# A change to a kernel

A Trainium2 kernel in Tile for eight cores. Each change is traced through the code before it is run; then its result is given, and at the end why.

## The inputs

From the reference program:

~~~python
D_MODEL = 1024
BATCH = 1
SEQ = 128
DEPTH = 2
DEC_BATCH = 1
DEC_SEQ = 256
PAST_LEN = 128
GRID_W = 64
MIX_WIDTH = D_MODEL
A_WIDTH = MIX_WIDTH // 2
A_HEADS = 4
A_V_DIM = A_WIDTH // A_HEADS
A_QK_DIM = A_V_DIM // 2
B_WIDTH = MIX_WIDTH // 4
C_WIDTH = MIX_WIDTH - A_WIDTH - B_WIDTH
C_GROUPS = 4
C_GROUP_DIM = C_WIDTH // C_GROUPS
CHUNK = 128
CONV_W = 3
D_FF = 4 * D_MODEL
Q_BLOCK = 128
ROPE_BASE = 10000.0
ROPE_AXIS_DIM = A_QK_DIM // 2
IN_WIDTH = 3 * A_WIDTH + 3 * B_WIDTH + 2 * C_WIDTH
EPS = 1e-6
kernel_name = 'hybrid_diffattn_conv_chunkmlp_prefix_dit'
_drawn_inputs = setup_float32
def setup_float32(seed: int = 0) -> dict:
    key = jax.random.key(0)
    ks = jax.random.split(key, 24)
    n = lambda k, s, sc: jax.random.normal(k, s, jnp.float32) * sc
    return {
        'x_prompt': n(ks[0], (BATCH, SEQ, D_MODEL), 1.0),
        'x_sample': n(ks[1], (DEC_BATCH, DEC_SEQ, D_MODEL), 1.0),
        'cache_k': n(ks[2], (DEC_BATCH, DEPTH, PAST_LEN, A_HEADS, 2 * A_QK_DIM), 1.0),
        'cache_v': n(ks[3], (DEC_BATCH, DEPTH, PAST_LEN, A_HEADS, A_V_DIM), 1.0),
        'c': n(ks[4], (DEC_BATCH, D_MODEL), 1.0),
        'c_ctx': n(ks[5], (D_MODEL,), 1.0),
        'w_mod': n(ks[6], (DEPTH, D_MODEL, 6 * D_MODEL), 0.5 * D_MODEL ** -0.5),
        'b_mod': n(ks[7], (DEPTH, 6 * D_MODEL), 0.02),
        'norm_mix': 1.0 + n(ks[8], (DEPTH, D_MODEL), 0.02),
        'norm_mlp': 1.0 + n(ks[9], (DEPTH, D_MODEL), 0.02),
        'w_in': n(ks[10], (DEPTH, D_MODEL, IN_WIDTH), D_MODEL ** -0.5),
        'lam_q1': n(ks[11], (DEPTH, A_QK_DIM), 0.1),
        'lam_k1': n(ks[12], (DEPTH, A_QK_DIM), 0.1),
        'lam_q2': n(ks[13], (DEPTH, A_QK_DIM), 0.1),
        'lam_k2': n(ks[14], (DEPTH, A_QK_DIM), 0.1),
        'subln': 1.0 + n(ks[15], (DEPTH, A_V_DIM), 0.02),
        'conv_w': n(ks[16], (DEPTH, CONV_W, B_WIDTH), CONV_W ** -0.5),
        'conv_b': n(ks[17], (DEPTH, B_WIDTH), 0.02),
        'w_s': n(ks[18], (DEPTH, C_GROUPS, CHUNK, CHUNK), CHUNK ** -0.5),
        'b_s': 1.0 + n(ks[19], (DEPTH, C_GROUPS, CHUNK), 0.02),
        'w_out': n(ks[20], (DEPTH, MIX_WIDTH, D_MODEL), MIX_WIDTH ** -0.5),
        'w_up': n(ks[21], (DEPTH, D_MODEL, D_FF), D_MODEL ** -0.5),
        'w_down': n(ks[22], (DEPTH, D_FF, D_MODEL), D_FF ** -0.5),
        'norm_final': 1.0 + n(ks[23], (D_MODEL,), 0.02),
    }
def setup_float32(seed=0):
    import zlib
    import numpy as np
    out = dict(_drawn_inputs(seed))
    spreads = {}
    factors = {'norm_mix': 2.843,
     'norm_mlp': 4.576,
     'lam_q1': 6.32,
     'lam_k1': 6.1,
     'lam_q2': 7.442,
     'lam_k2': 8.0,
     'subln': 64.0,
     'conv_b': 24.869,
     'b_s': 25.344,
     'norm_final': 8.447,
     'cache_k': 8.0,
     'cache_v': 8.0}
    for name, (base, spread) in spreads.items():
        noise = np.random.default_rng([zlib.crc32(name.encode()), seed]).standard_normal(out[name].shape)
        drawn = base * np.exp(spread * noise) if base else spread * noise
        out[name] = __import__('jax').numpy.asarray(drawn.astype(out[name].dtype))
    for name, factor in factors.items():
        out[name] = (out[name] * factor).astype(out[name].dtype)
    return out
def setup_inputs():
    return {k: jnp.asarray(v).astype(jnp.bfloat16) for k, v in setup_float32(0).items()}
~~~

## The kernel

This version passes the check below. Parts that the changes do not touch are left out, as marked.

~~~python
import heapq
import math
from contextlib import ExitStack
import ml_dtypes
import numpy as np
from concourse import bass, mybir
BF = mybir.dt.bfloat16
F32 = mybir.dt.float32
AF = mybir.ActivationFunctionType
OP = mybir.AluOpType
AX = mybir.AxisListType
ET = mybir.EngineType
G = [list(range(8))]
D = 1024
EPS = 1e-6
OFF = -200.0
def input_shard_spec():
    ax = ("core_a", "core_b", "hbm")
    return {
        "x_prompt": (None, None, ax),
        "x_sample": (None, None, ax),
        "w_out": (None, None, ax),
        "w_up": (None, None, ax),
        "w_down": (None, ax, None),
        "norm_mix": (None, ax),
        "norm_mlp": (None, ax),
        "norm_final": (ax,),
    }
def _tables():
# ... lines 30 to 58 left out
    return ident.astype(ml_dtypes.bfloat16), bf, f, small
def kernel(tc, ins, outs):
    with ExitStack() as es:
        _body(tc, tc.nc, ins, outs, es)
def _body(tc, nc, ins, outs, es):
    lam_init = [0.8 - 0.6 * math.exp(-0.3 * d) for d in range(2)]
    cst = es.enter_context(tc.sbuf_pool(name="cst", bufs=1))
    wts = es.enter_context(tc.sbuf_pool(name="wts", bufs=1))
    per = es.enter_context(tc.sbuf_pool(name="per", bufs=1))
    tmp = es.enter_context(tc.sbuf_pool(name="tmp", bufs=1))
    psp = es.enter_context(tc.psum_pool(name="psp", bufs=8))
    es.enter_context(tc.manual_schedule(engines={ET.PE, ET.Activation, ET.DVE, ET.SP}))
    def psum(shape, name, dt=F32):
        return psp.tile(shape, dt, name=name, tag="ps")
    last = [None]
    def mm(out, lhsT, rhs, start=True, stop=True):
        last[0] = nc.tensor.matmul(out, lhsT, rhs, start=start, stop=stop)
    def tr(out, in_, idn):
        last[0] = nc.tensor.transpose(out, in_, idn)
# ... lines 78 to 83 left out
    rowsA = cst.tile([20, 128], BF, name="rowsA")
    rowsB = cst.tile([23, 128], BF, name="rowsB")
    idt = cst.tile([128, 128], BF, name="idt")
    tab = cst.tile([128, 256], BF, name="tab")
    tabf = cst.tile([128, 640], F32, name="tabf")
    msk = cst.tile([128, 16], F32, name="msk")
# ... lines 90 to 93 left out
    xin = cst.tile([128, 3, 128], BF, name="xin")
    wmodA = wts.tile([128, 8, 256], BF, name="wmodA")
    wmodB = [wts.tile([128, 8, 512], BF, name="wmodB0"), wts.tile([128, 8, 768], BF, name="wmodB1")]
    win = [wts.tile([128, 3, 8, 128], BF, name=f"win{l}") for l in range(2)]
    wo = [wts.tile([128, 8, 128], BF, name=f"wo{l}") for l in range(2)]
    wup = [wts.tile([128, 8, 512], BF, name=f"wup{l}") for l in range(2)]
    wdn = [wts.tile([128, 4, 1024], BF, name=f"wdn{l}") for l in range(2)]
    wsn = cst.tile([128, 2, 2, 128], BF, name="wsn")
    bsr = cst.tile([2, 2, 128], BF, name="bsr")
    ck = cst.tile([128, 2, 128], BF, name="ck")
    cv = cst.tile([128, 2, 128], BF, name="cv")
    lamr = cst.tile([1, 4, 128], BF, name="lamr")
    nc.scalar.dma_start(out=rowsA[0:8, :], in_=ins["c_ctx"][:].rearrange("(k p) -> k p", p=128))
# ... lines 107 to 109 left out
    nc.scalar.dma_start(out=xin[:, 0, :], in_=ins["x_prompt"][0, :, :])
    nc.sync.dma_start(out=rowsA[18:20, :], in_=ins["norm_mix"][:, :])
    pid = nc.sync.partition_id()
    pv = nc.vector.partition_id()
    sel = (pv + 2) // 8 + pv // 4
    bview = ins["b_mod"]
    def brow(out, l, lo, w):
        nc.sync.dma_start(
            out=out.unsqueeze(1),
            in_=bview[l, lo : lo + 1024 * w].rearrange("(c a p) -> a c p", a=w, p=128)[:, bass.ds(pid, 1), :],
        )
# ... lines 121 to 129 left out
    for T in range(3):
        src = ins["w_in"][0].rearrange("(k p) (c j) -> p k c j", p=128, j=128)
# ... lines 132 to 153 left out
        src = ins["w_mod"][0, :, :].rearrange("(k p) (c j) -> p k c j", p=128, j=512)
# ... lines 155 to 200 left out
    def weights():
        for fn, dt in loads():
            d = fn()
            tc.add_manual_dep(
                d.ins, last[0].ins.name,
                mybir.DependencyInfo(mybir.DependencyClass.Sync, mybir.DependencyReason.DATA), reason="pace",
            )
            yield "X", dt, 0.25 * dt + 0.1
    ones = cst.tile([128, 128], BF, name="ones")
    onesf = cst.tile([8, 128], F32, name="onesf")
    epsc = cst.tile([128, 1], F32, name="epsc")
# ... lines 212 to 214 left out
    ubP = [per.tile([128, 130], BF, name=f"ubP{l}") for l in range(2)]
    ubS = [per.tile([128, 258], BF, name=f"ubS{l}") for l in range(2)]
# ... lines 217 to 220 left out
    colA = cst.tile([128, 20], F32, name="colA")
# ... lines 222 to 224 left out
    ex = cst.tile([128, 16], F32, name="ex")
    csil = cst.tile([128, 8, 4], BF, name="csil")
    csf = cst.tile([128, 16], F32, name="csf")
# ... lines 228 to 232 left out
    nc.vector.tensor_tensor(out=csf[:], in0=cc8, in1=ex[:], op=OP.mult)
    def hilo(dst, src, a):
        nc.vector.tensor_copy(dst[0], src)
        nc.vector.tensor_tensor(out=dst[1], in0=src, in1=dst[0], op=OP.subtract)
# ... lines 237 to 240 left out
    def add_pair(out, ps, bias):
        n = out.shape[1]
        lo = tmp.tile([128, 6, 2], F32, name="plo", bufs=2)
        nc.vector.tensor_copy(lo[:, 0:n, :], ps[:, :, 2:4])
        nc.vector.tensor_tensor(out=out, in0=ps[:, :, 0:2], in1=lo[:, 0:n, :], op=OP.add)
        if bias is not None:
            nc.vector.tensor_tensor(out=out, in0=out, in1=bias.unsqueeze(2).to_broadcast([128, n, 2]), op=OP.add)
# ... lines 248 to 251 left out
    modA = cst.tile([128, 2, 2], F32, name="modA")
    add_pair(modA[:], pmA[:], colA[:, 16:18])
    wpsum = psum([128, 512], "warm")
    def warm(n):
        for _ in range(n):
            mm(wpsum[:, 0:128], ident, ident)
    def gather(stream, dst, src):
        with tc.collective(replica_groups=G, shared_outs=[dst], sems=1, stream=stream) as cc:
            i0 = cc.remote_dma_broadcast_einops(dst, src, remote_sem=cc.sems[0], repeat="R p f -> S p R f")
            cc.wait_inc(cc.sems[0], i0, acquire=[dst])
    modgA = cst.tile([128, 8, 4], F32, name="modgA")
    gather("mv", modgA[:], modA[:].rearrange("p a b -> p (a b)"))
    vA = modgA[:].rearrange("p r (j m) -> p (r j) m", m=2).rearrange("p (s q) m -> p s q m", q=8)
    def sumsq(t, x):
        sq = tmp.tile([128, 128], BF, name=f"sq{t}", bufs=1)
        nc.scalar.activation(sq[:], x, AF.Square)
        pss = psum([1, 128], "pss")
        mm(pss[:], ones[:, 0:1], sq[:])
        ssr = tmp.tile([1, 128], F32, name=f"ssr{t}", bufs=2)
        nc.scalar.activation(ssr[:], pss[:], AF.Copy)
        return ssr
    xres = [None] * 3
    xps = psum([128, 3, 128], "xps", BF)
    for t in range(3):
        tr(xps[:, t, :], xin[:, t, :], ident)
    x0 = per.tile([128, 3, 128], F32, name="x0")
# ... lines 278 to 281 left out
    ss0 = [sumsq(t, xres[t]) for t in range(3)]
    warm(26)
    A1 = [cst.tile([128, 2], F32, name=f"A1_{l}") for l in range(2)]
    A2 = [cst.tile([128, 2], F32, name=f"A2_{l}") for l in range(2)]
    nc.vector.tensor_scalar(
        out=A1[0][:].unsqueeze(1), in0=vA[:, 1, bass.ds(pv, 1), :], scalar1=1.0, scalar2=colA[:, 18:19],
        op0=OP.add, op1=OP.mult,
    )
    def gather_norm(t, pay, ssr, w, name, tag, bufs):
        xall = tmp.tile([128, 8, w], BF, name=name, tag=tag, bufs=bufs)
        ssall = tmp.tile([8, 128], F32, name=f"ssall{t}", bufs=2)
        with tc.collective(replica_groups=G, shared_outs=[xall[:], ssall[:]], sems=2, stream=f"s{t}") as cc:
            i0 = cc.remote_dma_broadcast_einops(xall[:], pay[:], remote_sem=cc.sems[0], repeat="R p f -> S p R f")
            i1 = cc.remote_dma_broadcast_einops(ssall[:], ssr[:], remote_sem=cc.sems[1], repeat="R p f -> S (R p) f")
            cc.wait_inc(cc.sems[0], i0, acquire=[xall[:]])
            cc.wait_inc(cc.sems[1], i1, acquire=[ssall[:]])
        return xall, ssall
    sall = {}
    for l in range(2):
        for kind in ("in", "up"):
            sall[l, kind] = cst.tile([128, 8, 4], BF, name=f"sall{l}{kind}")
    xa = [None] * 3
    for t in (1, 2, 0):
        m = min(t, 1)
        A = A1[0][:, m : m + 1]
        pay = tmp.tile([128, 256], BF, name=f"pay0_{t}")
        nc.vector.tensor_scalar(out=pay[:, 0:128], in0=xres[t], scalar1=A, scalar2=None, op0=OP.mult)
        nc.vector.scalar_tensor_tensor(
            out=pay[:, 128:256], in0=xres[t], scalar=A, in1=pay[:, 0:128], op0=OP.mult, op1=OP.subtract
        )
        xa[t] = gather_norm(t, pay, ss0[t], 256, f"xalw{t}", f"recv{t}", 1)
# ... lines 313 to 320 left out
    flags = set()
    def spawn(at, g):
        seq[0] += 1
        heapq.heappush(heap, (at, seq[0], g))
    cur = [0.0]
    def fork(g, delay=0.0):
        spawn(cur[0] + delay, g)
    def until(*f):
        while not all(x in flags for x in f):
            yield None
    def drive():
        while heap:
            r, _, g = heapq.heappop(heap)
            cur[0] = r
            try:
                y = next(g)
            except StopIteration:
                continue
            if y is None:
                assert heap, "no step can go on"
                spawn(heap[0][0] + 1e-3, g)
                continue
            e, d = y[0], y[1]
            lat = y[2] if len(y) > 2 else HOP
            st = max(clk[e], r) if e != "-" else r
            clk[e] = st + d
            print("STEP", e, round(st + d, 2), last[0].ins.name, len(y) > 3 and y[3])
            spawn(st + d + lat, g)
    HOP = 0.13
    NC = 0.068
    modv = [cst.tile([128, 6, 2], F32, name=f"modv{l}") for l in range(2)]
    gA2 = [cst.tile([128, 2], F32, name=f"gA2_{l}") for l in range(2)]
    gA1 = cst.tile([128, 2], F32, name="gA1")
    gfin = cst.tile([128, 2], F32, name="gfin")
    colB = cst.tile([128, 23], F32, name="colB")
    modp = [cst.tile([128, 4, 2], F32, name="modp0"), cst.tile([128, 6, 2], F32, name="modp1")]
    modg = [cst.tile([128, 8, 8], F32, name="modg0"), cst.tile([128, 8, 12], F32, name="modg1")]
    def mod_vectors(l):
        yield from until("colB")
        n, s0 = (4, 2) if l == 0 else (6, 0)
        pm = psum([128, 6, 4], "pmB")
        for j in range(n):
            for k in range(8):
                mm(pm[:, j, :], wmodB[l][:, k, j * 128 : j * 128 + 128], csil[:, k, :], start=(k == 0), stop=(k == 7))
        yield "PE", 0.25 * n
        b0 = 0 if l == 0 else 4
        add_pair(modp[l][:], pm[:, 0:n, :], colB[:, b0 : b0 + n])
        yield "V", 0.5
        gather("mv", modg[l][:], modp[l][:].rearrange("p a b -> p (a b)"))
        yield "X", 0.1, 1.6
        v = modg[l][:].rearrange("p r (j m) -> p (r j) m", m=2).rearrange("p (s q) m -> p s q m", q=8)
        nc.vector.tensor_copy(modv[l][:, s0:6, :].unsqueeze(2), v[:, :, bass.ds(pv, 1), :])
        if l == 1:
            hilo([sall[1, "in"][:, :, 0:2], sall[1, "in"][:, :, 2:4]], v[:, 0, :, :], 2)
        hilo([sall[l, "up"][:, :, 0:2], sall[l, "up"][:, :, 2:4]], v[:, 3 - s0, :, :], 2)
        nc.vector.tensor_scalar(
            out=A2[l][:], in0=modv[l][:, 4, :], scalar1=1.0, scalar2=colB[:, 10 + l : 11 + l], op0=OP.add, op1=OP.mult
        )
        nc.vector.tensor_tensor(out=gA2[l][:], in0=modv[l][:, 2, :], in1=A2[l][:], op=OP.mult)
        if l == 1:
            nc.vector.tensor_scalar(
                out=A1[1][:], in0=modv[1][:, 1, :], scalar1=1.0, scalar2=colA[:, 19:20], op0=OP.add, op1=OP.mult
            )
            nc.vector.tensor_tensor(out=gA1[:], in0=modv[0][:, 5, :], in1=A1[1][:], op=OP.mult)
            nc.vector.tensor_scalar(
                out=gfin[:], in0=modv[1][:, 5, :], scalar1=colB[:, 12:13], scalar2=None, op0=OP.mult
            )
        flags.add(("mod", l))
        yield "V", 0.8
    brows = {}
    def bias_rows(l, kind):
        if (l, kind) != (0, "in"):
            yield from until(("mod", l))
        n = 3 if kind == "in" else 4
        c0 = 0 if kind == "in" else 3
        pb = psum([128, 4, 4], "pb")
        for T in range(n):
            for k in range(8):
                w = win[l][:, T, k, :] if kind == "in" else wup[l][:, k, T * 128 : T * 128 + 128]
                mm(pb[:, T, :], w, sall[l, kind][:, k, :], start=(k == 0), stop=(k == 7))
        yield "PE", 0.25 * n
        bc = tmp.tile([128, 4, 2], F32, name="bc", bufs=2)
        add_pair(bc[:, 0:n, :], pb[:, 0:n, :], None)
        b2 = tmp.tile([128, 2, 2 * n], BF, name=f"b2{kind}", bufs=2)
        hilo([b2[:, 0, :], b2[:, 1, :]], bc[:, 0:n, :].rearrange("p a b -> p (a b)"), 2)
        yield "V", 0.6
        pb2 = psum([4 * n, 128], "pb2", BF)
        tr(pb2[:], b2[:].rearrange("p a b -> p (a b)"), ident)
        yield "PE", 0.07
        lh = cst.tile([4 * n, n, 128], BF, name=f"lh{l}{kind}")
        nc.vector.tensor_tensor(
            out=lh[:], in0=pb2[:].unsqueeze(1).to_broadcast([4 * n, n, 128]),
            in1=msk[0 : 4 * n, c0 : c0 + n].unsqueeze(2).to_broadcast([4 * n, n, 128]), op=OP.mult,
        )
        brows[l, kind] = lh
        flags.add((kind, l))
        yield "V", 0.55
    diag = [cst.tile([128, 3, 128], BF, name=f"diag{l}") for l in range(2)]
    wsT = [cst.tile([128, 2, 128], BF, name=f"wsT{l}") for l in range(2)]
    ckT = cst.tile([128, 2, 128], BF, name="ckT")
    subc = cst.tile([128, 2], F32, name="subc")
    nl = cst.tile([128, 2], F32, name="nl")
    idf = cst.tile([128, 128], F32, name="idf")
    def consts_a():
        pb = psum([128, 23], "ptB", BF)
        tr(pb[:], rowsB[:], ident[0:23, 0:23])
        yield "PE", 0.07
        nc.vector.tensor_copy(colB[:], pb[:])
        nc.vector.tensor_copy(idf[:], ident)
        flags.add("colB")
        lm = cst.tile([1, 2, 128], F32, name="lm")
        nc.vector.tensor_tensor(out=lm[:], in0=lamr[:, 0:4:2, :], in1=lamr[:, 1:4:2, :], op=OP.mult)
        ls = cst.tile([1, 4], F32, name="ls")
        nc.vector.reduce_sum(ls[:], lm[:].rearrange("o a (l d) -> o (a l) d", l=2), axis=AX.X)
        for l in range(2):
            nc.vector.tensor_scalar(
                out=subc[:, l : l + 1], in0=colB[:, 21 + l : 22 + l], scalar1=1.0 - lam_init[l], scalar2=None, op0=OP.mult
            )
        yield "V", 1.1
        le = cst.tile([1, 4], F32, name="le")
        nc.scalar.activation(le[:], ls[:], AF.Exp)
        for l in range(2):
            for j in range(3):
                c0 = 13 + l * 3 + j
                nc.scalar.activation(diag[l][:, j, :], ident, AF.Copy, scale=colB[:, c0 : c0 + 1])
        yield "S", 1.9, -1.6
        ld = cst.tile([1, 2], F32, name="ld")
        nc.vector.tensor_tensor(out=ld[:], in0=le[:, 2:4], in1=le[:, 0:2], op=OP.subtract)
        yield "V", 0.07
        pl = psum([128, 2], "pl")
        mm(pl[:], onesf[0:1, :], ld[:])
        yield "PE", 0.03
        for l in range(2):
            nc.vector.tensor_scalar(out=nl[:, l : l + 1], in0=pl[:, l : l + 1], scalar1=-lam_init[l], scalar2=None, op0=OP.add)
        flags.add("ca")
        yield "V", 0.15
    def consts_b():
        pk = psum([128, 2, 128], "pk", BF)
        for l in range(2):
            tr(pk[:, l, :], ck[:, l, :], ident)
        pw = psum([128, 2, 2, 128], "pw", BF)
        for l in range(2):
            for g in range(2):
                tr(pw[:, l, g, :], wsn[:, l, g, :], ident)
        yield "PE", 0.5
        nc.scalar.activation(ckT[:], pk[:], AF.Copy)
        for l in range(2):
            nc.scalar.activation(wsT[l][:], pw[:, l, :, :], AF.Copy)
        flags.add("cb")
        yield "S", 0.9
    kvst = {}
    shared = [[None] * 3 for _ in range(2)]
    normst = {}
    def norm_scale(t, l, which, ssall, n):
        m = min(t, 1)
        pr = psum([128, 128], "pr")
        mm(pr[:], onesf[:], ssall[:])
        yield "PE", 0.27
        lnt = tmp.tile([128, 128], F32, name=f"lnt{t}")
        nc.scalar.activation(lnt[:], pr[:], AF.Ln, bias=epsc[:], scale=1.0 / D)
        yield "S", 0.25
        sg = tmp.tile([n, 128], BF, name=f"sg{t}{n}")
        nc.scalar.activation(sg[:], lnt[0:n, :], AF.Exp, scale=0.5, bias=msk[0:n, 7 + m : 8 + m])
        rs = tmp.tile([128, 128], F32, name=f"rs{t}", bufs=2)
        nc.scalar.activation(rs[:], lnt[:], AF.Exp, scale=-0.5)
        yield "S", 0.5
        if which == "up":
            rs2 = tmp.tile([128, 128], F32, name=f"rs2{t}")
            nc.vector.tensor_tensor(out=rs2[:], in0=rs[:], in1=rs[:], op=OP.mult)
            rs = rs2
            yield "V", 0.2
        normst[t, l, which] = (rs, sg)
        flags.add((t, l, which))
    def next_norm(t, pay, x, key, w=128):
        xall = tmp.tile([128, 8, w], BF, name=f"xall{t}", bufs=2)
        ssall = tmp.tile([8, 128], F32, name=f"ssall{t}", bufs=2)
        sq = tmp.tile([128, 128], BF, name=f"sq{t}")
        nc.scalar.activation(sq[:], x, AF.Square)
        yield "S", 0.2
        pss = psum([1, 128], "pss")
        mm(pss[:], ones[:, 0:1], sq[:])
        yield "PE", 0.07
        ssr = tmp.tile([1, 128], F32, name=f"ssr{t}", bufs=2)
        nc.scalar.activation(ssr[:], pss[:], AF.Copy)
        yield "S", 0.2, 0.0
        with tc.collective(replica_groups=G, shared_outs=[xall[:], ssall[:]], sems=2, stream=f"s{t}") as cc:
            i0 = cc.remote_dma_broadcast_einops(xall[:], pay[:], remote_sem=cc.sems[0], repeat="R p f -> S p R f")
            i1 = cc.remote_dma_broadcast_einops(ssall[:], ssr[:], remote_sem=cc.sems[1], repeat="R p f -> S (R p) f")
            cc.wait_inc(cc.sems[0], i0, acquire=[xall[:]])
            cc.wait_inc(cc.sems[1], i1, acquire=[ssall[:]])
        normst[key] = (xall, ssall)
        yield "X", 0.74, 1.4
    def residual(t, ps, g, gA, x, xA, name):
        pay = tmp.tile([128, 128], BF, name=f"pay{t}", bufs=2)
        nc.vector.scalar_tensor_tensor(out=pay[:], in0=ps, scalar=gA, in1=xA, op0=OP.mult, op1=OP.add)
        xn = per.tile([128, 128], F32, name=name)
        nc.vector.scalar_tensor_tensor(out=xn[:], in0=ps, scalar=g, in1=x, op0=OP.mult, op1=OP.add)
        return pay, xn[:]
    xAs = {}
    def times(t, x, l, which):
        m = min(t, 1)
        yield from until(("mod", l))
        if which == 0:
            A = A2[l][:, m : m + 1]
        elif l == 0:
            yield from until(("mod", 1))
            A = A1[1][:, m : m + 1]
        else:
            A = colB[:, 12:13]
        xA = tmp.tile([128, 128], F32, name=f"xA{t}", bufs=2)
        nc.vector.tensor_scalar(out=xA[:], in0=x, scalar1=A, scalar2=None, op0=OP.mult)
        xAs[t, l, which] = xA
        flags.add(("xA", t, l, which))
        yield "V", 0.2
    def side_paths(t, l, qk0, vtok, res):
        ub = (ubS if t else ubP)[l]
        uo = 1 + max(t - 1, 0) * 128
        yield from until("ca", "cb")
        pcm = psum([128, 2, 128], "pcm")
        for j in range(3):
            mm(pcm[:, 0, :], diag[l][:, j, :], ub[:, uo - 1 + j : uo + 127 + j], start=(j == 0), stop=(j == 2))
        mm(pcm[:, 1, :], hot, bsr[:, l, :], start=True, stop=False)
        for g in range(2):
            mm(pcm[g * 64 : g * 64 + 64, 1, :], vtok[:, g * 64 : g * 64 + 64], wsT[l][:, g, :], start=False, stop=True)
        yield "PE", 6 * NC
        nc.vector.scalar_tensor_tensor(
            out=res[:, 1, :], in0=pcm[:, 0, :], scalar=colB[:, 19 + l : 20 + l], in1=qk0[:, 0, :], op0=OP.add, op1=OP.mult
        )
        nc.vector.tensor_tensor(out=res[:, 2, :], in0=pcm[:, 1, :], in1=qk0[:, 0, :], op=OP.mult)
        flags.add(("side", t, l))
        yield "V", 0.46
    def kv_out(l, kv, kk):
# ... lines 553 to 559 left out
        kv2 = per.tile([128, 2, 128], BF, name=f"kv2{l}")
        nc.scalar.activation(kv2[:, 0, :], pkt[:], AF.Copy)
        nc.scalar.activation(kv2[:, 1, :], kv, AF.Copy)
        yield "S", 0.35
        kvall = per.tile([128, 8, 256], BF, name=f"kvall{l}")
        gather("kv", kvall[:], kv2[:].rearrange("p a b -> p (a b)"))
        yield "X", 1.5, 2.0 if l else 26.0
        nc.sync.dma_start(out=outs[2][0, l, :, :, :], in_=kvall[:, 0:4, 0:128])
        nc.sync.dma_start(out=outs[3][0, l, :, :, :], in_=kvall[:, 0:4, 128:256])
        yield "X", 1.5
    def softmax_half(t, l, c, q, blocks, st):
        nb = len(blocks)
        ps = psum([128, nb, 128], f"psc{c}")
        r = slice(c * 64, c * 64 + 64)
        for b, (kb, _) in enumerate(blocks):
# ... lines 575 to 579 left out
        nm = tmp.tile([128, 2], F32, name=f"nm{t}{c}", bufs=2)
# ... lines 581 to 583 left out
        p = tmp.tile([128, nb * 128], BF, name=f"p{t}{c}")
        sm = tmp.tile([128, 1], F32, name=f"sm{t}{c}", bufs=2)
        nc.scalar.activation(p[:], s2, AF.Exp, bias=nm[:, 1:2], scale=0.125, accum_out=sm[:])
        yield "S", 0.26 + 0.107 * nb
        rc = tmp.tile([128, 1], F32, name=f"rc{t}{c}", bufs=2)
        dg = tmp.tile([128, 128], BF, name=f"dg{t}{c}")
# ... lines 590 to 599 left out
    def attention(t, l, q, blocks, res):
# ... lines 601 to 613 left out
        aT = tmp.tile([128, nb, 128], BF, name=f"aT{t}")
# ... lines 615 to 617 left out
        for b, (_, vb) in enumerate(blocks):
            mm(po[:], vb, aT[:, b, :], start=(b == 0), stop=(b == nb - 1))
        yield "PE", nb * NC
        sq = tmp.tile([128, 128], BF, name=f"osq{t}")
# ... lines 622 to 626 left out
        lnt = tmp.tile([128, 128], F32, name=f"lno{t}")
        nc.scalar.activation(lnt[:], pn[:], AF.Ln, bias=epsc[:], scale=1.0 / 128)
        ro = tmp.tile([128, 128], F32, name=f"ro{t}")
# ... lines 630 to 635 left out
    def stream(t):
        m = min(t, 1)
        x = xres[t]
        xall, ssall = xa[t]
        for l in range(2):
            fork(times(t, x, l, 0))
            fork(norm_scale(t, l, "in", ssall, 12), 0.2)
            ps = psum([128, 3, 128], "psin")
            for T in range(3):
                fine = l == 0 and T < 2
                for k in range(8):
                    mm(ps[:, T, :], win[l][:, T, k, :], xall[:, k, 0:128], start=(T == 0 and k == 0), stop=False)
                    if fine:
                        mm(ps[:, T, :], win[l][:, T, k, :], xall[:, k, 128:256], start=False, stop=False)
                yield "PE", (16 if fine else 8) * NC, 0.0
            yield from until(("in", l), (t, l, "in"))
            rs, sg = normst[t, l, "in"]
            for T in range(3):
                mm(ps[:, T, :], brows[l, "in"][:, T, :], sg[:], start=False, stop=(T == 2))
            yield "PE", 3 * NC
            qkv = tmp.tile([128, 3, 128], BF, name=f"qkv{t}", bufs=2)
            if l == 0:
                qkf = tmp.tile([128, 2, 128], F32, name=f"qkf{t}")
# ... lines 659 to 671 left out
            vtok = tmp.tile([128, 128], BF, name=f"vtok{t}", bufs=2)
# ... lines 673 to 681 left out
            if t:
                m1 = tmp.tile([128, 2, 128], F32, name=f"m1{t}")
                m2 = tmp.tile([128, 2, 128], F32, name=f"m2{t}")
                qk = tmp.tile([128, 2, 128], BF, name=f"qk{t}", bufs=2)
# ... lines 686 to 694 left out
                if l == 0:
                    ql = tmp.tile([128, 128], BF, name=f"ql{t}")
# ... lines 697 to 715 left out
            res = tmp.tile([128, 3, 128], BF, name=f"res{t}")
            fork(side_paths(t, l, qk0, vtok, res), 1.0)
            yield from attention(t, l, q, blocks, res)
            yield from until(("side", t, l))
            mine = tmp.tile([128, 128], BF, name=f"mine{t}", bufs=2)
            nc.vector.tensor_copy(mine[:].unsqueeze(1), res[:, bass.ds(sel, 1), :])
            yield "V", 0.1
            mall = tmp.tile([128, 8, 128], BF, name=f"mall{t}")
            gather(f"s{t}", mall[:], mine[:])
            yield "X", 0.73, 1.4
            yield from until(("xA", t, l, 0))
            pw = psum([128, 128], "pwo")
            for k in range(8):
                mm(pw[:], wo[l][:, k, :], mall[:, k, :], start=(k == 0), stop=(k == 7))
            yield "PE", 8 * NC
            pay, x = residual(
                t, pw[:], modv[l][:, 2, m : m + 1], gA2[l][:, m : m + 1], x, xAs[t, l, 0][:], f"xa{l}_{t}"
            )
            yield "V", 0.53
            fork(times(t, x, l, 1), 0.3)
            yield from next_norm(t, pay, x, (t, l, "xu"))
            xall, ssall = normst[t, l, "xu"]
            fork(norm_scale(t, l, "up", ssall, 16), 0.2)
            pu = [psum([128, 2, 128], f"pu{h}") for h in range(2)]
            a1 = tmp.tile([128, 4, 128], BF, name=f"a1{t}")
            a2 = tmp.tile([128, 4, 128], BF, name=f"a2{t}")
            for h in range(2):
                for f in range(2):
                    o = (2 * h + f) * 128
                    for k in range(8):
                        mm(pu[h][:, f, :], wup[l][:, k, o : o + 128], xall[:, k, :], start=(f == 0 and k == 0), stop=False)
                    yield "PE", 8 * NC, 0.0
                if h == 1:
                    yield from until(("up", l), (t, l, "up"))
                    rs2, sg = normst[t, l, "up"]
                    for f in range(4):
                        mm(pu[f // 2][:, f % 2, :], brows[l, "up"][:, f, :], sg[:], start=False, stop=(f % 2 == 1))
                    yield "PE", 4 * NC
            nc.scalar.activation(a1[:, 0:2, :], pu[0][:], AF.Relu)
            nc.vector.tensor_scalar(out=a1[:, 2:4, :], in0=pu[1][:], scalar1=0.0, scalar2=None, op0=OP.max)
            yield "V", 0.335
            nc.vector.tensor_tensor(out=a2[:, 0:2, :], in0=a1[:, 0:2, :], in1=a1[:, 0:2, :], op=OP.mult)
            nc.vector.tensor_tensor(out=a2[:, 2:4, :], in0=a1[:, 2:4, :], in1=a1[:, 2:4, :], op=OP.mult)
            yield "V", 0.4
            part = tmp.tile([128, 8, 128], BF, name=f"part{t}")
            pd = [psum([128, 4, 128], f"pd{h}") for h in range(2)]
            for h in range(2):
                for k in range(4):
# ... lines 764 to 770 left out
                else:
                    yield "PE", 16 * NC
                    nc.vector.tensor_copy(part[:, 4:6, :], pd[1][:, 0:2, :])
                    nc.scalar.activation(part[:, 6:8, :], pd[1][:, 2:4, :], AF.Copy)
                    yield "V", 0.34
            recv = tmp.tile([128, 8, 128], BF, name=f"recv{t}", tag=f"recv{t}")
            with tc.collective(replica_groups=G, shared_outs=[recv[:]], sems=1, stream=f"s{t}") as cc:
                i0 = cc.remote_dma_broadcast_einops(recv[:], part[:], remote_sem=cc.sems[0], rearrange="R p S f -> S p R f")
                cc.wait_inc(cc.sems[0], i0, acquire=[recv[:]])
            yield "X", 0.75, 1.5
            yield from until(("xA", t, l, 1))
            pr = psum([128, 128], "prs")
            for k in range(8):
                mm(pr[:], ident, recv[:, k, :], start=(k == 0), stop=(k == 7))
            yield "PE", 8 * NC
            t1 = tmp.tile([128, 128], F32, name=f"t1{t}")
            nc.vector.tensor_tensor(out=t1[:], in0=pr[:], in1=rs2[:], op=OP.mult)
            gA = gA1 if l == 0 else gfin
            pay, x = residual(t, t1[:], modv[l][:, 5, m : m + 1], gA[:, m : m + 1], x, xAs[t, l, 1][:], f"xb{l}_{t}")
            yield "V", 0.85
            if l == 0:
                yield from next_norm(t, pay, x, (t, 1, "xi"))
                xall, ssall = normst[t, 1, "xi"]
        py = psum([128, 128], "py", BF)
        tr(py[:], pay[:], ident)
        yield "PE", NC
        yt = tmp.tile([128, 128], BF, name=f"yt{t}")
        nc.vector.tensor_copy(yt[:], py[:])
        yield "V", 0.2
        yield from next_norm(t, yt, x, (t, 2, "fin"))
        yall, ssall = normst[t, 2, "fin"]
        pr = psum([128, 1], "prf")
        mm(pr[:], ssall[:], onesf[:, 0:1])
        yield "PE", 0.05
        ln1 = tmp.tile([128, 1], F32, name=f"ln1{t}")
        nc.scalar.activation(ln1[:], pr[:], AF.Ln, bias=epsc[:], scale=1.0 / D)
        rs1 = tmp.tile([128, 1], F32, name=f"rs1{t}")
        nc.scalar.activation(rs1[:], ln1[:], AF.Exp, scale=-0.5)
        yield "S", 0.4
        yo = tmp.tile([128, 1024], BF, name=f"yo{t}", tag=f"part{t}")
        nc.vector.tensor_scalar(
            out=yo[:], in0=yall[:].rearrange("p a b -> p (a b)"), scalar1=rs1[:], scalar2=None, op0=OP.mult
        )
        if t == 0:
            nc.sync.dma_start(out=outs[0][0, :, :], in_=yo[:])
        else:
            nc.sync.dma_start(out=outs[1][0, (t - 1) * 128 : t * 128, :], in_=yo[:])
        yield "V", 0.4
    T0 = 11.5
    spawn(T0 + 0.5, weights())
    spawn(T0 + 4.0, consts_a())
    spawn(T0 + 0.2, bias_rows(0, "in"))
    spawn(T0 + 1.6, stream(1))
    spawn(T0 + 3.1, stream(2))
    spawn(T0 + 4.6, stream(0))
    spawn(T0 + 8.5, mod_vectors(0))
    spawn(T0 + 10.0, consts_b())
    spawn(T0 + 19.0, bias_rows(0, "up"))
    spawn(T0 + 32.0, mod_vectors(1))
    spawn(T0 + 36.0, bias_rows(1, "in"))
    spawn(T0 + 46.0, bias_rows(1, "up"))
    drive()
~~~

## The check

Each version is built for the chip and then run in the instruction-level simulator with its race detector on. The run must end, and the outputs must be finite and agree with the reference within bounds. A version can fail by a data race, a semaphore race, a deadlock, NaN or inf, wrong values, a read of memory that it has not written, or a refusal by the build. The simulator fills memory that was never written with NaN and refuses most reads of bytes that still belong to an earlier tile. Tile gives a tile its slot at its first write; tiles of one tag take their slots in the order in which the code first writes them, while other ready work may be reordered; a deadlock over slots is found when the kernel is built. The race detector takes semaphore waits and drains, with what follows from them, as order. Queue order serves between TensorE's matmuls and transposes, except in the row-tile case below; on another engine it does not order a compute instruction's write after an earlier compute instruction's read, whatever the distance. It also counts as data races, when nothing orders them, two engines on one PSUM bank and 32-partition quadrant, reads included; two matmuls from different row tiles of one tiling mode into one bank and quadrant; and two Pool instructions in which different Q7 cores both read or both write the same 16 partitions, the cores being counted from each operand's start partition. A wait on an engine's compute instruction covers its earlier compute instructions. Most reads of SBUF or PSUM bytes last written under another tensor's name are refused, padding included.

## Change 1, to the kernel above

~~~diff
--- before.py
+++ after.py
@@ -103,6 +103,39 @@
     ck = cst.tile([128, 2, 128], BF, name="ck")
     cv = cst.tile([128, 2, 128], BF, name="cv")
     lamr = cst.tile([1, 4, 128], BF, name="lamr")
+    xalw = [per.tile([128, 8, 256], BF, name=f"xalw{t}") for t in range(3)]
+    xall_ = [per.tile([128, 8, 128], BF, name=f"xall{t}") for t in range(3)]
+    mall_ = [per.tile([128, 8, 128], BF, name=f"mall{t}") for t in range(3)]
+    recv_ = [per.tile([128, 8, 128], BF, name=f"recv{t}") for t in range(3)]
+    part_ = [per.tile([128, 8, 128], BF, name=f"part{t}") for t in range(3)]
+    ss_ = [[per.tile([8, 128], F32, name=f"ss{t}_{i}") for i in range(5)] for t in range(3)]
+    kvall_ = [per.tile([128, 8, 256], BF, name=f"kvall{l}") for l in range(2)]
+    modgA = per.tile([128, 8, 4], F32, name="modgA")
+    modg = [per.tile([128, 8, 8], F32, name="modg0"), per.tile([128, 8, 12], F32, name="modg1")]
+    dsts = [*xalw, *xall_, *mall_, *recv_, *kvall_, modgA, *modg] + [x for r in ss_ for x in r]
+    NS = 54
+    cc = es.enter_context(
+        tc.collective(replica_groups=G, shared_outs=[x[:] for x in dsts], sems=NS, stream="all")
+    )
+    used = [1]
+    sources = []
+    turn = {}
+    def source(shape, name, t, dt=BF):
+        k = (name, t)
+        i = turn[k] = turn.get(k, -1) + 1
+        if i < 2:
+            turn[k, i] = per.tile(shape, dt, name=f"{name}{t}_{i}")
+        return turn[k, i % 2]
+    def send(dst, src, **pattern):
+        sem = cc.sems[used[0]]
+        used[0] += 1
+        sources.append(src)
+        n = cc.remote_dma_broadcast_einops(dst, src, remote_sem=sem, local_sem=cc.sems[0], **pattern)
+        cc.wait_inc(sem, n, acquire=[dst])
+    def gather(dst, src):
+        send(dst, src, repeat="R p f -> S p R f")
+    def gather_row(dst, src):
+        send(dst, src, repeat="R p f -> S (R p) f")
     nc.scalar.dma_start(out=rowsA[0:8, :], in_=ins["c_ctx"][:].rearrange("(k p) -> k p", p=128))
     nc.scalar.dma_start(out=rowsA[8:16, :], in_=ins["c"][0, :].rearrange("(k p) -> k p", p=128))
     nc.scalar.dma_start(out=idt[:], in_=d_ident[:, :])
@@ -255,19 +288,14 @@
     def warm(n):
         for _ in range(n):
             mm(wpsum[:, 0:128], ident, ident)
-    def gather(stream, dst, src):
-        with tc.collective(replica_groups=G, shared_outs=[dst], sems=1, stream=stream) as cc:
-            i0 = cc.remote_dma_broadcast_einops(dst, src, remote_sem=cc.sems[0], repeat="R p f -> S p R f")
-            cc.wait_inc(cc.sems[0], i0, acquire=[dst])
-    modgA = cst.tile([128, 8, 4], F32, name="modgA")
-    gather("mv", modgA[:], modA[:].rearrange("p a b -> p (a b)"))
+    gather(modgA[:], modA[:].rearrange("p a b -> p (a b)"))
     vA = modgA[:].rearrange("p r (j m) -> p (r j) m", m=2).rearrange("p (s q) m -> p s q m", q=8)
     def sumsq(t, x):
         sq = tmp.tile([128, 128], BF, name=f"sq{t}", bufs=1)
         nc.scalar.activation(sq[:], x, AF.Square)
         pss = psum([1, 128], "pss")
         mm(pss[:], ones[:, 0:1], sq[:])
-        ssr = tmp.tile([1, 128], F32, name=f"ssr{t}", bufs=2)
+        ssr = source([1, 128], "ssr", t, F32)
         nc.scalar.activation(ssr[:], pss[:], AF.Copy)
         return ssr
     xres = [None] * 3
@@ -287,29 +315,22 @@
         out=A1[0][:].unsqueeze(1), in0=vA[:, 1, bass.ds(pv, 1), :], scalar1=1.0, scalar2=colA[:, 18:19],
         op0=OP.add, op1=OP.mult,
     )
-    def gather_norm(t, pay, ssr, w, name, tag, bufs):
-        xall = tmp.tile([128, 8, w], BF, name=name, tag=tag, bufs=bufs)
-        ssall = tmp.tile([8, 128], F32, name=f"ssall{t}", bufs=2)
-        with tc.collective(replica_groups=G, shared_outs=[xall[:], ssall[:]], sems=2, stream=f"s{t}") as cc:
-            i0 = cc.remote_dma_broadcast_einops(xall[:], pay[:], remote_sem=cc.sems[0], repeat="R p f -> S p R f")
-            i1 = cc.remote_dma_broadcast_einops(ssall[:], ssr[:], remote_sem=cc.sems[1], repeat="R p f -> S (R p) f")
-            cc.wait_inc(cc.sems[0], i0, acquire=[xall[:]])
-            cc.wait_inc(cc.sems[1], i1, acquire=[ssall[:]])
-        return xall, ssall
     sall = {}
     for l in range(2):
         for kind in ("in", "up"):
             sall[l, kind] = cst.tile([128, 8, 4], BF, name=f"sall{l}{kind}")
     xa = [None] * 3
-    for t in (1, 2, 0):
+    for t in (0, 1, 2):
         m = min(t, 1)
         A = A1[0][:, m : m + 1]
-        pay = tmp.tile([128, 256], BF, name=f"pay0_{t}")
+        pay = source([128, 256], "payw", t)
         nc.vector.tensor_scalar(out=pay[:, 0:128], in0=xres[t], scalar1=A, scalar2=None, op0=OP.mult)
         nc.vector.scalar_tensor_tensor(
             out=pay[:, 128:256], in0=xres[t], scalar=A, in1=pay[:, 0:128], op0=OP.mult, op1=OP.subtract
         )
-        xa[t] = gather_norm(t, pay, ss0[t], 256, f"xalw{t}", f"recv{t}", 1)
+        gather(xalw[t][:], pay[:])
+        gather_row(ss_[t][0][:], ss0[t][:])
+        xa[t] = (xalw[t], ss_[t][0])
     last[0] = nc.vector.tensor_copy(sall[0, "in"][:, :, 0:2], vA[:, 0, :, :])
     nc.vector.tensor_tensor(
         out=sall[0, "in"][:, :, 2:4], in0=vA[:, 0, :, :], in1=sall[0, "in"][:, :, 0:2], op=OP.subtract
@@ -347,6 +368,7 @@
             print("STEP", e, round(st + d, 2), last[0].ins.name, len(y) > 3 and y[3])
             spawn(st + d + lat, g)
     HOP = 0.13
+    XP, XL = 0.4, 0.35
     NC = 0.068
     modv = [cst.tile([128, 6, 2], F32, name=f"modv{l}") for l in range(2)]
     gA2 = [cst.tile([128, 2], F32, name=f"gA2_{l}") for l in range(2)]
@@ -354,7 +376,6 @@
     gfin = cst.tile([128, 2], F32, name="gfin")
     colB = cst.tile([128, 23], F32, name="colB")
     modp = [cst.tile([128, 4, 2], F32, name="modp0"), cst.tile([128, 6, 2], F32, name="modp1")]
-    modg = [cst.tile([128, 8, 8], F32, name="modg0"), cst.tile([128, 8, 12], F32, name="modg1")]
     def mod_vectors(l):
         yield from until("colB")
         n, s0 = (4, 2) if l == 0 else (6, 0)
@@ -366,8 +387,9 @@
         b0 = 0 if l == 0 else 4
         add_pair(modp[l][:], pm[:, 0:n, :], colB[:, b0 : b0 + n])
         yield "V", 0.5
-        gather("mv", modg[l][:], modp[l][:].rearrange("p a b -> p (a b)"))
-        yield "X", 0.1, 1.6
+        yield "-", 0.0, XP
+        gather(modg[l][:], modp[l][:].rearrange("p a b -> p (a b)"))
+        yield "X", 0.1, XL
         v = modg[l][:].rearrange("p r (j m) -> p (r j) m", m=2).rearrange("p (s q) m -> p s q m", q=8)
         nc.vector.tensor_copy(modv[l][:, s0:6, :].unsqueeze(2), v[:, :, bass.ds(pv, 1), :])
         if l == 1:
@@ -471,49 +493,37 @@
     kvst = {}
     shared = [[None] * 3 for _ in range(2)]
     normst = {}
-    def norm_scale(t, l, which, ssall, n):
+    def norm_scale(t, l, which, n, pr):
         m = min(t, 1)
-        pr = psum([128, 128], "pr")
-        mm(pr[:], onesf[:], ssall[:])
-        yield "PE", 0.27
         lnt = tmp.tile([128, 128], F32, name=f"lnt{t}")
         nc.scalar.activation(lnt[:], pr[:], AF.Ln, bias=epsc[:], scale=1.0 / D)
         yield "S", 0.25
         sg = tmp.tile([n, 128], BF, name=f"sg{t}{n}")
         nc.scalar.activation(sg[:], lnt[0:n, :], AF.Exp, scale=0.5, bias=msk[0:n, 7 + m : 8 + m])
+        yield "S", 0.29
         rs = tmp.tile([128, 128], F32, name=f"rs{t}", bufs=2)
-        nc.scalar.activation(rs[:], lnt[:], AF.Exp, scale=-0.5)
-        yield "S", 0.5
-        if which == "up":
-            rs2 = tmp.tile([128, 128], F32, name=f"rs2{t}")
-            nc.vector.tensor_tensor(out=rs2[:], in0=rs[:], in1=rs[:], op=OP.mult)
-            rs = rs2
-            yield "V", 0.2
+        nc.scalar.activation(rs[:], lnt[:], AF.Exp, scale=-0.5 if which == "in" else -1.0)
         normst[t, l, which] = (rs, sg)
         flags.add((t, l, which))
-    def next_norm(t, pay, x, key, w=128):
-        xall = tmp.tile([128, 8, w], BF, name=f"xall{t}", bufs=2)
-        ssall = tmp.tile([8, 128], F32, name=f"ssall{t}", bufs=2)
+        yield "S", 0.2
+    def sums(t, x, ss, key):
         sq = tmp.tile([128, 128], BF, name=f"sq{t}")
         nc.scalar.activation(sq[:], x, AF.Square)
         yield "S", 0.2
         pss = psum([1, 128], "pss")
         mm(pss[:], ones[:, 0:1], sq[:])
         yield "PE", 0.07
-        ssr = tmp.tile([1, 128], F32, name=f"ssr{t}", bufs=2)
+        ssr = source([1, 128], "ssr", t, F32)
         nc.scalar.activation(ssr[:], pss[:], AF.Copy)
-        yield "S", 0.2, 0.0
-        with tc.collective(replica_groups=G, shared_outs=[xall[:], ssall[:]], sems=2, stream=f"s{t}") as cc:
-            i0 = cc.remote_dma_broadcast_einops(xall[:], pay[:], remote_sem=cc.sems[0], repeat="R p f -> S p R f")
-            i1 = cc.remote_dma_broadcast_einops(ssall[:], ssr[:], remote_sem=cc.sems[1], repeat="R p f -> S (R p) f")
-            cc.wait_inc(cc.sems[0], i0, acquire=[xall[:]])
-            cc.wait_inc(cc.sems[1], i1, acquire=[ssall[:]])
-        normst[key] = (xall, ssall)
-        yield "X", 0.74, 1.4
+        yield "S", 0.16
+        gather_row(ss[:], ssr[:])
+        normst[key] = ss
+        flags.add(key)
+        yield "X", 0.02, 0.4
     def residual(t, ps, g, gA, x, xA, name):
-        pay = tmp.tile([128, 128], BF, name=f"pay{t}", bufs=2)
+        pay = source([128, 128], "pay", t)
         nc.vector.scalar_tensor_tensor(out=pay[:], in0=ps, scalar=gA, in1=xA, op0=OP.mult, op1=OP.add)
-        xn = per.tile([128, 128], F32, name=name)
+        xn = tmp.tile([128, 128], F32, name=f"xn{t}", bufs=2)
         nc.vector.scalar_tensor_tensor(out=xn[:], in0=ps, scalar=g, in1=x, op0=OP.mult, op1=OP.add)
         return pay, xn[:]
     xAs = {}
@@ -528,10 +538,10 @@
         else:
             A = colB[:, 12:13]
         xA = tmp.tile([128, 128], F32, name=f"xA{t}", bufs=2)
-        nc.vector.tensor_scalar(out=xA[:], in0=x, scalar1=A, scalar2=None, op0=OP.mult)
+        nc.scalar.activation(xA[:], x, AF.Copy, scale=A)
         xAs[t, l, which] = xA
         flags.add(("xA", t, l, which))
-        yield "V", 0.2
+        yield "S", 0.3
     def side_paths(t, l, qk0, vtok, res):
         ub = (ubS if t else ubP)[l]
         uo = 1 + max(t - 1, 0) * 128
@@ -561,12 +571,14 @@
         nc.scalar.activation(kv2[:, 0, :], pkt[:], AF.Copy)
         nc.scalar.activation(kv2[:, 1, :], kv, AF.Copy)
         yield "S", 0.35
-        kvall = per.tile([128, 8, 256], BF, name=f"kvall{l}")
-        gather("kv", kvall[:], kv2[:].rearrange("p a b -> p (a b)"))
+        kvall = kvall_[l]
+        gather(kvall[:], kv2[:].rearrange("p a b -> p (a b)"))
         yield "X", 1.5, 2.0 if l else 26.0
-        nc.sync.dma_start(out=outs[2][0, l, :, :, :], in_=kvall[:, 0:4, 0:128])
-        nc.sync.dma_start(out=outs[3][0, l, :, :, :], in_=kvall[:, 0:4, 128:256])
-        yield "X", 1.5
+        for h in range(2):
+            o, c = outs[2 + h], slice(128 * h, 128 * h + 128)
+            for hf in range(2):
+                nc.sync.dma_start(out=o[0, l, :, 2 * hf : 2 * hf + 2, :], in_=kvall[:, 2 * hf : 2 * hf + 2, c])
+                yield "X", 0.4, 0.8
     def softmax_half(t, l, c, q, blocks, st):
         nb = len(blocks)
         ps = psum([128, nb, 128], f"psc{c}")
@@ -638,16 +650,20 @@
         x = xres[t]
         xall, ssall = xa[t]
         for l in range(2):
-            fork(times(t, x, l, 0))
-            fork(norm_scale(t, l, "in", ssall, 12), 0.2)
+            fork(times(t, x, l, 0), 0.5)
             ps = psum([128, 3, 128], "psin")
+            pr = psum([128, 128], "pr")
             for T in range(3):
                 fine = l == 0 and T < 2
                 for k in range(8):
                     mm(ps[:, T, :], win[l][:, T, k, :], xall[:, k, 0:128], start=(T == 0 and k == 0), stop=False)
                     if fine:
                         mm(ps[:, T, :], win[l][:, T, k, :], xall[:, k, 128:256], start=False, stop=False)
-                yield "PE", (16 if fine else 8) * NC, 0.0
+                if T == 0:
+                    mm(pr[:], onesf[:], ssall[:])
+                    yield "PE", (16 if fine else 8) * NC + 0.27, 0.0
+                    fork(norm_scale(t, l, "in", 12, pr), 0.1)
+            yield "PE", (24 if l == 0 else 16) * NC, 0.0
             yield from until(("in", l), (t, l, "in"))
             rs, sg = normst[t, l, "in"]
             for T in range(3):
@@ -717,12 +733,13 @@
             fork(side_paths(t, l, qk0, vtok, res), 1.0)
             yield from attention(t, l, q, blocks, res)
             yield from until(("side", t, l))
-            mine = tmp.tile([128, 128], BF, name=f"mine{t}", bufs=2)
+            mine = source([128, 128], "mine", t)
             nc.vector.tensor_copy(mine[:].unsqueeze(1), res[:, bass.ds(sel, 1), :])
             yield "V", 0.1
-            mall = tmp.tile([128, 8, 128], BF, name=f"mall{t}")
-            gather(f"s{t}", mall[:], mine[:])
-            yield "X", 0.73, 1.4
+            mall = mall_[t]
+            yield "-", 0.0, XP
+            gather(mall[:], mine[:])
+            yield "X", 0.73, XL
             yield from until(("xA", t, l, 0))
             pw = psum([128, 128], "pwo")
             for k in range(8):
@@ -732,32 +749,40 @@
                 t, pw[:], modv[l][:, 2, m : m + 1], gA2[l][:, m : m + 1], x, xAs[t, l, 0][:], f"xa{l}_{t}"
             )
             yield "V", 0.53
-            fork(times(t, x, l, 1), 0.3)
-            yield from next_norm(t, pay, x, (t, l, "xu"))
-            xall, ssall = normst[t, l, "xu"]
-            fork(norm_scale(t, l, "up", ssall, 16), 0.2)
+            fork(sums(t, x, ss_[t][1 + 2 * l], (t, l, "xu")))
+            fork(times(t, x, l, 1), 0.6)
+            xall, ssall = xall_[t], ss_[t][1 + 2 * l]
+            yield "-", 0.0, XP - 0.27
+            gather(xall[:], pay[:])
+            yield "X", 0.73, XL
+            yield from until((t, l, "xu"))
             pu = [psum([128, 2, 128], f"pu{h}") for h in range(2)]
+            pr = psum([128, 128], "pr")
             a1 = tmp.tile([128, 4, 128], BF, name=f"a1{t}")
             a2 = tmp.tile([128, 4, 128], BF, name=f"a2{t}")
-            for h in range(2):
-                for f in range(2):
-                    o = (2 * h + f) * 128
-                    for k in range(8):
-                        mm(pu[h][:, f, :], wup[l][:, k, o : o + 128], xall[:, k, :], start=(f == 0 and k == 0), stop=False)
-                    yield "PE", 8 * NC, 0.0
-                if h == 1:
-                    yield from until(("up", l), (t, l, "up"))
-                    rs2, sg = normst[t, l, "up"]
-                    for f in range(4):
-                        mm(pu[f // 2][:, f % 2, :], brows[l, "up"][:, f, :], sg[:], start=False, stop=(f % 2 == 1))
-                    yield "PE", 4 * NC
+            for f in range(4):
+                for k in range(8):
+                    mm(
+                        pu[f // 2][:, f % 2, :], wup[l][:, k, f * 128 : f * 128 + 128], xall[:, k, :],
+                        start=(f % 2 == 0 and k == 0), stop=False,
+                    )
+                if f == 0:
+                    mm(pr[:], onesf[:], ssall[:])
+                    yield "PE", 8 * NC + 0.27, 0.0
+                    fork(norm_scale(t, l, "up", 16, pr), 0.1)
+            yield "PE", 24 * NC, 0.0
+            yield from until(("up", l), (t, l, "up"))
+            rs2, sg = normst[t, l, "up"]
+            for f in range(4):
+                mm(pu[f // 2][:, f % 2, :], brows[l, "up"][:, f, :], sg[:], start=False, stop=(f % 2 == 1))
+            yield "PE", 4 * NC
             nc.scalar.activation(a1[:, 0:2, :], pu[0][:], AF.Relu)
             nc.vector.tensor_scalar(out=a1[:, 2:4, :], in0=pu[1][:], scalar1=0.0, scalar2=None, op0=OP.max)
             yield "V", 0.335
             nc.vector.tensor_tensor(out=a2[:, 0:2, :], in0=a1[:, 0:2, :], in1=a1[:, 0:2, :], op=OP.mult)
             nc.vector.tensor_tensor(out=a2[:, 2:4, :], in0=a1[:, 2:4, :], in1=a1[:, 2:4, :], op=OP.mult)
             yield "V", 0.4
-            part = tmp.tile([128, 8, 128], BF, name=f"part{t}")
+            part = part_[t]
             pd = [psum([128, 4, 128], f"pd{h}") for h in range(2)]
             for h in range(2):
                 for k in range(4):
@@ -773,11 +798,10 @@
                     nc.vector.tensor_copy(part[:, 4:6, :], pd[1][:, 0:2, :])
                     nc.scalar.activation(part[:, 6:8, :], pd[1][:, 2:4, :], AF.Copy)
                     yield "V", 0.34
-            recv = tmp.tile([128, 8, 128], BF, name=f"recv{t}", tag=f"recv{t}")
-            with tc.collective(replica_groups=G, shared_outs=[recv[:]], sems=1, stream=f"s{t}") as cc:
-                i0 = cc.remote_dma_broadcast_einops(recv[:], part[:], remote_sem=cc.sems[0], rearrange="R p S f -> S p R f")
-                cc.wait_inc(cc.sems[0], i0, acquire=[recv[:]])
-            yield "X", 0.75, 1.5
+            recv = recv_[t]
+            yield "-", 0.0, XP
+            send(recv[:], part[:], rearrange="R p S f -> S p R f")
+            yield "X", 0.75, XL
             yield from until(("xA", t, l, 1))
             pr = psum([128, 128], "prs")
             for k in range(8):
@@ -789,16 +813,24 @@
             pay, x = residual(t, t1[:], modv[l][:, 5, m : m + 1], gA[:, m : m + 1], x, xAs[t, l, 1][:], f"xb{l}_{t}")
             yield "V", 0.85
             if l == 0:
-                yield from next_norm(t, pay, x, (t, 1, "xi"))
-                xall, ssall = normst[t, 1, "xi"]
+                fork(sums(t, x, ss_[t][2], (t, 1, "xi")))
+                xall, ssall = xall_[t], ss_[t][2]
+                yield "-", 0.0, XP - 0.27
+                gather(xall[:], pay[:])
+                yield "X", 0.73, XL
+                yield from until((t, 1, "xi"))
         py = psum([128, 128], "py", BF)
         tr(py[:], pay[:], ident)
         yield "PE", NC
-        yt = tmp.tile([128, 128], BF, name=f"yt{t}")
-        nc.vector.tensor_copy(yt[:], py[:])
-        yield "V", 0.2
-        yield from next_norm(t, yt, x, (t, 2, "fin"))
-        yall, ssall = normst[t, 2, "fin"]
+        yt = source([128, 128], "yt", t)
+        nc.scalar.activation(yt[:], py[:], AF.Copy)
+        yield "S", 0.2
+        yall, ssall = mall_[t], ss_[t][4]
+        fork(sums(t, x, ss_[t][4], (t, 2, "fin")))
+        yield "-", 0.0, XP
+        gather(yall[:], yt[:])
+        yield "X", 0.73, XL
+        yield from until((t, 2, "fin"))
         pr = psum([128, 1], "prf")
         mm(pr[:], ssall[:], onesf[:, 0:1])
         yield "PE", 0.05
@@ -807,26 +839,30 @@
         rs1 = tmp.tile([128, 1], F32, name=f"rs1{t}")
         nc.scalar.activation(rs1[:], ln1[:], AF.Exp, scale=-0.5)
         yield "S", 0.4
-        yo = tmp.tile([128, 1024], BF, name=f"yo{t}", tag=f"part{t}")
+        yo = part_[t][:].rearrange("p a b -> p (a b)")
         nc.vector.tensor_scalar(
-            out=yo[:], in0=yall[:].rearrange("p a b -> p (a b)"), scalar1=rs1[:], scalar2=None, op0=OP.mult
+            out=yo, in0=yall[:].rearrange("p a b -> p (a b)"), scalar1=rs1[:], scalar2=None, op0=OP.mult
         )
         if t == 0:
-            nc.sync.dma_start(out=outs[0][0, :, :], in_=yo[:])
+            nc.sync.dma_start(out=outs[0][0, :, :], in_=yo)
         else:
-            nc.sync.dma_start(out=outs[1][0, (t - 1) * 128 : t * 128, :], in_=yo[:])
+            nc.sync.dma_start(out=outs[1][0, (t - 1) * 128 : t * 128, :], in_=yo)
         yield "V", 0.4
     T0 = 11.5
     spawn(T0 + 0.5, weights())
-    spawn(T0 + 4.0, consts_a())
+    spawn(T0 + 5.0, consts_a())
     spawn(T0 + 0.2, bias_rows(0, "in"))
-    spawn(T0 + 1.6, stream(1))
-    spawn(T0 + 3.1, stream(2))
-    spawn(T0 + 4.6, stream(0))
+    spawn(T0 + 1.6, stream(0))
+    spawn(T0 + 3.1, stream(1))
+    spawn(T0 + 4.6, stream(2))
     spawn(T0 + 8.5, mod_vectors(0))
-    spawn(T0 + 10.0, consts_b())
-    spawn(T0 + 19.0, bias_rows(0, "up"))
+    spawn(T0 + 9.0, consts_b())
+    spawn(T0 + 15.0, bias_rows(0, "up"))
     spawn(T0 + 32.0, mod_vectors(1))
     spawn(T0 + 36.0, bias_rows(1, "in"))
     spawn(T0 + 46.0, bias_rows(1, "up"))
     drive()
+    cc.wait_inc(
+        cc.sems[0], nc.gpsimd.remote_dma_broadcast_local_sem_inc * (used[0] - 1),
+        acquire_for_writing=sources, block_collective=True,
+    )
~~~

### Trace

1. Hunks in order.
 (a) Receive tiles (`xalw`, `xall_`, `mall_`, `recv_`, `ss_`, `kvall_`, `modgA`, `modg`) and `part_` are now allocated in `per` ahead of the collective (`kvall` was in `per` already). One collective opens with `NS = 54` and stream "all". `source` rotates two tiles per (name, t). `send` takes a fresh semaphore per transfer, with `cc.sems[0]` as common local semaphore.
 (b) The `mv` gather and `ssr` use these; `gather_norm` goes; first sends run t = 0, 1, 2.
 (c) `norm_scale` receives `pr` from the stream; for "up" it uses `scale=-1.0` and drops `rs2`.
 (d) `next_norm` becomes forked `sums` plus a gather in the stream; `xn` moves to `tmp`, bufs=2; `xA` moves to ScalarE.
 (e) The kv output is split in four DMAs.
 (f) Each stream allocates `pr`; `mall_[t]` also serves as `yall`; `yo` overwrites `part_[t]`.
 (g) Spawn times change; a final wait on `cc.sems[0]` is added.

2. Semaphore count. `used` starts at 1. Sends: modgA 1; first payloads 3 x 2 = 6; modg 2; kvall 2 (one per layer, if `kv_out` is forked once per layer). Per stream: each layer has mall, xall, ss, recv = 4, so 8; xi adds 2; fin adds 2; 12 in all, 36 for three. Total 47, the highest index is 47, below 54. Each remote semaphore has one transfer and one wait, so no second increment can meet its wait. The local one is waited on once, for 47 increments (`used[0] - 1`). All cores trace the same program, so the indices agree. No semaphore race is visible.

3. Does `source` index properly? First call: `turn.get(k, -1) + 1` is 0, a tile goes under `(k, 0)`. Second: 1, a tile under `(k, 1)`. Third: i = 2, nothing allocated, returns `turn[k, 0]`. The keys `k` and `(k, i)` are distinct. `ssr` is called five times per t: slots 0,1,0,1,0. `pay` four times: 0,1,0,1. `mine` twice, `yt` and `payw` once.

4. May a source be rewritten while an earlier remote DMA still reads it? The local semaphore is waited on only at the end, so it does not order this. Take `ssr` slot 0: sent at the start, rewritten at xi. The xi `sums` follows this core's wait on `recv` from every core. A peer's `part` comes from its "up" phase, after attention, whose input used `rs`, `sg` from `ss_[t][0]`, read only after its wait on this core's row. So the read ended before the peer signalled. Slot 1 (xu, l=0) is rewritten at xu, l=1: between lie the peers' recv sends, whose `pu` groups used `sg` from `ss_[t][1]`. Slot 0 again, xi to fin: the peers' l=1 mall sends lie between.

5. Same for `pay`: slot 0 is sent at xu l=0 and rewritten at xu l=1; the peers' recv and xi data were awaited between. Slot 1 is sent at xi and rewritten at the end, after l=1 mall arrived. `part_[t]`: l=0 sent, l=1 rewritten after all peers' xi data arrived, which needed their complete recv. `yo` overwrites it after the fin data, which every peer forms only from its complete l=1 recv. Each order is a chain of semaphore waits, which the detector takes as order.

6. May a peer overwrite a receive buffer still being read here? `xall_[t]`: xu l=0 is read by the `pu` matmuls; a peer sends xi only after receiving this core's `part`, which depends on those matmuls. xi is read by `ps`; a peer sends xu l=1 only after this core's `mine`, which follows attention. `mall_[t]`: l=0 read by `pw`; a peer's l=1 mall needs this core's xi, later than `residual`. The third use as `yall` needs this core's l=1 `part`, later than l=1 `pw`. `recv_[t]`: l=0 read by `prs`; a peer's l=1 `part` needs this core's xi payload, computed from `prs`. All close.

7. `ss_` indices: 0 first, `1 + 2 * l` gives 1 and 3, xi 2, fin 4. Five tiles, each written once. Readers of indices 1 to 4 come after `until((t, l, "xu"))`, `until((t, 1, "xi"))` or `until((t, 2, "fin"))`, which `sums` sets after `gather_row` has traced its wait; index 0 is gathered before the streams are traced. No read precedes its write.

8. `norm_scale` arguments: both forks pass `(t, l, which, n, pr)` with 12 and 16, after `mm(pr[:], onesf[:], ssall[:])`. `exp(-1.0 * ln)` equals rs squared, what `rs2` held. The flag is set before the last yield, but after all tiles were traced. Nothing else takes the old signature in the printed lines.

9. PSUM slots: eight banks share tag "ps". In the input phase a stream holds `psin` and briefly `pr`; in the up phase two `pu` and briefly `pr`. Three streams parked on ("up", l) hold six, leaving two for `pb` then `pb2`. `pr` is freed by a ScalarE Ln forked 0.1 later, which awaits no flag. `bias_rows(0, "up")` at T0+15 and `bias_rows(1, "up")` at T0+46 are timed for the up phases. No certain cycle follows, though the attention tiles are partly left out.

10. `xn` with bufs=2: xa0, xb0, xa1, xb1 take 0,1,0,1. xa0's last reader is the xb0 residual, with `times` and `sums` already flagged; xb0's is the xa1 residual. No live tile is needed at reuse. `rs` with bufs=2 is read at `t1` before a third allocation.

11. Could moving prompt first and `consts_a` to T0+5.0 make attention read `nl` or `subc` before they are traced? `side_paths` has `until("ca", "cb")`; attention's own guard lies in left-out lines, so this is not decided here.

12. Operands: `nc.scalar.activation(xA[:], x, AF.Copy, scale=A)` has a [128, 1] fp32 scale, legal as in the `diag` copies. `yt` reads bf16 PSUM on ScalarE into SBUF; the Trainium skill's PSUM page allows any read dtype there. The `pr` matmul into its own bank does not clear `psin` or `pu` bits.

13. kv output: `kvall[:, 2*hf : 2*hf+2, c]` with hf 0,1 covers rows 0 to 3, both column halves, as before. `kvall_` has one use per layer.

14. Space: receive and send tiles go from about 47 to 51.5 KiB; `xn` falls from 6 to 3 and `rs2` frees 1.5. The total is nearly level.

15. Deadlock between cores: each send and its wait are traced in one order on every core, and nothing sent depends on a later trace step. The first unmet wait always has its sends issuable.

16. Weighing: no fault was followed to failure. The riskiest access is the rewrite of `part_[t]` and the `source` slots without a local completion wait; `cc.wait_inc(sem, n, acquire=[dst])` closes it through the peers' answers. Residual risks are the builder's acceptance of that rewrite before `acquire_for_writing`, and attention's unseen guard. The forecast is a pass.

Verdict before the run: it passes the check (chance of passing: 64 in 100).

### Result

The version passed the check.

## Why change 1 passed

A near version deadlocked:

~~~text
concourse.bass_interp.DeadlockException: Deadlock detected!
Tile pay0_1829 (needed by I-1830, InstTensorScalarPtr from kernel.py::518) is waiting for a slot of tag 'pay0' (without tag= or offset=, a tile's tag is its name) of pool 'tmp' (bufs=2); all of that tag's slots are held by pay0_1355, pay0_921.
If the tiles on a line above must be live at the same time, raise bufs= for their tag or give some of them another tag.
Core 0, ins I-1832, InstTensorScalarPtr from kernel.py::520 deadlocked waiting for instruction I-1830, InstTensorScalarPtr from kernel.py::518 to start in instruction I-1832
[cut]
~~~

From that version to this one (the hunks that bear on the fault; 3 others are left out):

~~~diff
--- before.py
+++ after.py
@@ -120,4 +120,11 @@
     used = [1]
     sources = []
+    turn = {}
+    def source(shape, name, t, dt=BF):
+        k = (name, t)
+        i = turn[k] = turn.get(k, -1) + 1
+        if i < 2:
+            turn[k, i] = per.tile(shape, dt, name=f"{name}{t}_{i}")
+        return turn[k, i % 2]
     def send(dst, src, **pattern):
         sem = cc.sems[used[0]]
@@ -289,5 +296,5 @@
         pss = psum([1, 128], "pss")
         mm(pss[:], ones[:, 0:1], sq[:])
-        ssr = tmp.tile([1, 128], F32, name=f"ssr{t}", bufs=3)
+        ssr = source([1, 128], "ssr", t, F32)
         nc.scalar.activation(ssr[:], pss[:], AF.Copy)
         return ssr
@@ -507,5 +514,5 @@
         mm(pss[:], ones[:, 0:1], sq[:])
         yield "PE", 0.07
-        ssr = tmp.tile([1, 128], F32, name=f"ssr{t}", bufs=3)
+        ssr = source([1, 128], "ssr", t, F32)
         nc.scalar.activation(ssr[:], pss[:], AF.Copy)
         yield "S", 0.16
@@ -515,5 +522,5 @@
         yield "X", 0.02, 0.4
     def residual(t, ps, g, gA, x, xA, name):
-        pay = tmp.tile([128, 128], BF, name=f"pay{t}", bufs=2)
+        pay = source([128, 128], "pay", t)
         nc.vector.scalar_tensor_tensor(out=pay[:], in0=ps, scalar=gA, in1=xA, op0=OP.mult, op1=OP.add)
         xn = tmp.tile([128, 128], F32, name=f"xn{t}", bufs=2)
~~~

The place that could most easily have broken is the reuse of send buffers before any local completion is waited for. `source` creates at most two `per` tiles per name and stream (`if i < 2:`) and then returns `turn[k, i % 2]`. A third call therefore rewrites an existing tile and asks for no slot.

The near version took a new tile each time: `pay = tmp.tile([128, 128], BF, name=f"pay{t}", bufs=2)`. Its message names `pay0_1829` waiting while `pay0_1355` and `pay0_921` hold both slots. `residual` runs four times per stream, so the third tile, the first residual of layer 1, had no slot.

The language rule is that a tile is released after all its accessors. Every source goes into `sources`, which the last wait takes as `acquire_for_writing=sources`; that wait, or the close of the collective, likely holds the release. It is traced after the third `pay` and, with that tile in `sources` too, depends on it, hence a cycle. `ssr` with `bufs=3` and five tiles per stream would have met the same limit (not run).

A rewrite of a fixed tile is not held by that last wait, because here it is traced before that wait and asks for no slot. The order comes from the peers. Slot 0 of `pay` is rewritten after `recv` and xi data have come from every core, and those were computed from what it sent. `cc.wait_inc(sem, n, acquire=[dst])` makes that chain.

On a chip. No chip run of this version is shown, and a pass in the simulator leaves that open.

The trace in hindsight. Steps 4 and 5 decided it: they follow each rewritten source through the peers' answers. Step 3 counts two tiles and the reuse, but the trace never asks what new pool tiles would have done, so the slot cycle that `source` avoids is not named.

Step 14 is false in "from about 47 to 51.5 KiB" for receive and send tiles: with `modgA` and `modg` (0.75 KiB) and the tiles that `source` now makes (8.25 KiB) it is 56 to 60.5, with the unchanged `kv2`, `modA` and `modp` not counted. The growth of 4.5 KiB stands, and `xn` and `rs2` give 4.5 back.

The pass settles the builder's acceptance of rewrites before `acquire_for_writing`, the bank question of step 9, attention's unseen guard in step 11 and the space. Steps 9 and 11 rested on left-out lines, and step 2 on one `kv_out` call per layer.

To carry over. When completion of sends is waited for only once at the end, count the send tiles taken from each rotating tag against its `bufs`. If fixed tiles are reused instead, check that data received from every peer proves each earlier send was finished.
